# A change to a kernel

A Trainium2 kernel in raw Bass. Each change is traced through the code before it is run; then its result is given, and at the end why.

## The inputs

From the reference program:

~~~python
D_MODEL = 1024
BATCH = 1
SEQ = 512
DEPTH = 1
CHUNK = 64
N_META = 16
D_CONV = D_MODEL // 4
CONV_WIDTH = 31
N_Q_HEADS = 8
N_KV_HEADS = 2
HEAD_DIM = 64
D_ATTN = N_Q_HEADS * HEAD_DIM
D_KV = N_KV_HEADS * HEAD_DIM
WINDOW = 128
N_PREV_CHUNKS = WINDOW // CHUNK - 1
N_HGRN_HEADS = 4
HGRN_DIM = 64
D_HGRN = N_HGRN_HEADS * HGRN_DIM
D_MIX = D_CONV + D_ATTN + D_HGRN
IN_SPLITS = (2 * D_CONV, D_ATTN, D_KV, D_KV, D_HGRN, D_HGRN, D_HGRN, D_HGRN)
D_IN_PROJ = 2 * D_CONV + D_ATTN + 2 * D_KV + 4 * D_HGRN
N_GROUPS = 4
EXPERTS_PER_GROUP = 8
N_EXPERTS = N_GROUPS * EXPERTS_PER_GROUP
TOP_K = 2
D_EXPERT = D_MODEL // 4
EPS = 1e-6
kernel_name = "hymba_chunked_conv_swa_hgrn2_hmoe"
_drawn_inputs = setup_inputs
def setup_inputs(seed: int = 0) -> dict:
    key = jax.random.key(seed)
    ks = jax.random.split(key, 24)
    def n(k, shape, scale):
        return scale * jax.random.normal(k, shape, jnp.float32)
    return {
        "x": n(ks[0], (BATCH, SEQ, D_MODEL), 1.0),
        "meta_tokens": n(ks[1], (N_META, D_MODEL), 1.0),
        "mix_norm": 1.0 + n(ks[2], (DEPTH, D_MODEL), 0.02),
        "w_in": n(ks[3], (DEPTH, D_MODEL, D_IN_PROJ), D_MODEL ** -0.5),
        "conv_dw_w": n(ks[4], (DEPTH, CONV_WIDTH, D_CONV), CONV_WIDTH ** -0.5),
        "conv_dw_b": n(ks[5], (DEPTH, D_CONV), 0.02),
        "conv_ln_g": 1.0 + n(ks[6], (DEPTH, D_CONV), 0.02),
        "conv_ln_b": n(ks[7], (DEPTH, D_CONV), 0.02),
        "attn_sinks": n(ks[8], (DEPTH, N_Q_HEADS), 0.5),
        "hgrn_lb_logits": n(ks[9], (DEPTH, D_HGRN), 0.5),
        "hgrn_norm_g": 1.0 + n(ks[10], (DEPTH, D_HGRN), 0.02),
        "w_out": n(ks[11], (DEPTH, D_MIX, D_MODEL), D_MIX ** -0.5),
        "ffn_norm": 1.0 + n(ks[12], (DEPTH, D_MODEL), 0.02),
        "w_router_group": n(ks[13], (DEPTH, D_MODEL, N_GROUPS), D_MODEL ** -0.5),
        "b_router_group": n(ks[14], (DEPTH, N_GROUPS), 0.01),
        "w_router_expert": n(ks[15], (DEPTH, D_MODEL, N_EXPERTS), D_MODEL ** -0.5),
        "b_router_expert": n(ks[16], (DEPTH, N_EXPERTS), 0.01),
        "w_exp_gate": n(ks[17], (DEPTH, N_EXPERTS, D_MODEL, D_EXPERT), D_MODEL ** -0.5),
        "w_exp_up": n(ks[18], (DEPTH, N_EXPERTS, D_MODEL, D_EXPERT), D_MODEL ** -0.5),
        "w_exp_down": n(ks[19], (DEPTH, N_EXPERTS, D_EXPERT, D_MODEL), D_EXPERT ** -0.5),
        "final_norm": 1.0 + n(ks[20], (D_MODEL,), 0.02),
    }
def setup_inputs(seed=0):
    import zlib
    import numpy as np
    out = dict(_drawn_inputs(seed))
    spreads = {}
    factors = {'conv_ln_g': 9.369,
     'conv_ln_b': 3.949,
     'attn_sinks': 15.319,
     'hgrn_norm_g': 11.845,
     'b_router_group': 11.442,
     'b_router_expert': 12.745,
     'final_norm': 8.67,
     'ffn_norm': 2.673}
    for name, (base, spread) in spreads.items():
        noise = np.random.default_rng([zlib.crc32(name.encode()), seed]).standard_normal(out[name].shape)
        drawn = base * np.exp(spread * noise) if base else spread * noise
        out[name] = __import__('jax').numpy.asarray(drawn.astype(out[name].dtype))
    for name, factor in factors.items():
        out[name] = (out[name] * factor).astype(out[name].dtype)
    return out
~~~

## The kernel

This version passes the check below. Parts that the changes do not touch are left out, as marked.

~~~python
import numpy as np
import concourse.bass as bass
from concourse import mybir
from collections import namedtuple
from contextlib import ExitStack
F32 = mybir.dt.float32
I32 = mybir.dt.int32
U32 = mybir.dt.uint32
ALU = mybir.AluOpType
ACT = mybir.ActivationFunctionType
AX = mybir.AxisListType.X
P = 128
D = 1024
KT = D // P
SEQ = 512
NT = SEQ // P
META = 16
# ... lines 18 to 20 left out
HD = 64
# ... lines 22 to 26 left out
BC = 64
XS = 2
RING = 7
SLOTS = 4
HELD = RING - SLOTS
HEAVY, MID = 4, 10
AT_MID = RING + HEAVY
AT_LIGHT = AT_MID + MID - HELD
LIGHT = NE - AT_LIGHT
MID_COL = HEAVY
# ... lines 37 to 40 left out
ET = NT - 1
# ... lines 42 to 48 left out
ROWS_A, ROWS_B = 64, 32
def rest_row(n):
    return ROWS_B * n
def rows_plan():
    first = [("early", c, [(2 * c + n, ROWS_A * n, ROWS_A) for n in range(2)]) for c in range(EARLY)]
    rest = [("picked", AT_REST + c, [(p, rest_row(n), ROWS_B) for n, p in enumerate(ps)]) for c, ps in enumerate(REST)]
    heavy = [("late", p - RING, [(p, 0, 64), (p, 64, 64)]) for p in range(RING, AT_MID)]
    mids = [*range(SLOTS, RING), *range(AT_MID, AT_LIGHT)]
    mid = [("late", MID_COL + m // 2, [(p, 64 * n, 64) for n, p in enumerate(mids[m:m + 2])]) for m in range(0, MID, 2)]
# ... lines 58 to 64 stand in the diff
ORDER = [(0, 0), (0, 1), (1, 0), (1, 1), (2, 0), (1, 2), (1, 3), (2, 1)]
ORDER += [(i, n) for i in range(AT_ONCE, len(PLAN)) for n in range(len(PLAN[i][2]))]
assert sorted(ORDER) == [(i, n) for i, c in enumerate(PLAN) for n in range(len(c[2]))]
# ... lines 68 to 73 left out
BLOCKS = []
# ... lines 75 to 81 left out
TURNED_IN.update({END_OF[i - 1]: i for i in range(AT_ONCE, len(PLAN))})
assert all(b < min(n for n, k in enumerate(BLOCKS) if k.i == i) and (i < 2 or b > END_OF[i - 2]) for b, i in TURNED_IN.items())
KIND = [k for k, _, _ in PLAN]
# ... lines 85 to 90 stand in the diff
GATHERED = [i for i, k in enumerate(KIND) if k != "picked"]
PICKED = KIND.index("picked")
def buffer_of(i):
    return GATHERED.index(i) % XS
# ... lines 95 to 103 left out
K_ID = 0
# ... lines 105 to 108 left out
K_MEAN = K_TRI + P
# ... lines 110 to 125 left out
EDGE = META + 2 * P
# ... lines 127 to 142 left out
        same = s // (2 * h) == t // (2 * h)
# ... lines 144 to 161 left out
def trunk(nc, x, w_in, attn_sinks, w_out, ffn_norm, w_router_group, b_router_group, w_router_expert,
          b_router_expert, final_norm, w_exp, turned, params, table, normed, expert_out, resid, out):
    ctx = ExitStack()
    with ctx:
        def sb(name, shape, dt=F32, of=ctx):
# ... lines 167 to 174 stand in the diff
        cst = sb("cst", [P, K_ALL])
        cols = sb("cols", [P, 78 + KT])
# ... lines 177 to 179 left out
        gathered = sb("gathered", [P, D])[:, :]
# ... lines 181 to 183 left out
        area_m = sb("area_m", [P, KT * SEQ])
        area_g = sb("area_g", [P, KT * D_IN])
        at = [0]
# ... lines 187 to 193 left out
        xr = [kept[:, j * D:(j + 1) * D] for j in range(NT - 1)] + [xs[:, NT - 1, :]]
# ... lines 195 to 225 left out
        at[0] = KT * D_IN - (4 * SEQ + 2 * NT * KW + NT * P + P + KT)
# ... lines 227 to 240 left out
        at[0] = K_DEAD
        fold = cut(cst, NG + NE)
        at[0] = K_DEAD + KT * (NG + NE)
        h_low = cut(cst, 4 * P).rearrange("p (k t) -> p k t", k=4)
        gain = area_h[:, 3 * D:4 * D]
        gain_out = gain
# ... lines 247 to 252 left out
        at[0] = 7 * KT * DE
# ... lines 254 to 273 left out
        ident = cst[:, K_ID:K_ID + P]
        eps = cst[:, K_EPS:K_EPS + 1]
        one = cst[:, K_ONE:K_ONE + 1]
        ss, rstd = stat[:, 0:5], stat[:, 5:10]
        d_cst, d_rest, d_par, d_sink = sem("d_cst"), sem("d_rest"), sem("d_par"), sem("d_sink")
        d_x = [sem(f"d_x{j}") for j in range(NT)]
        d_win = [sem(f"d_win{i}") for i in range(7)]
# ... lines 281 to 298 left out
        slot_of = [area_w[:, PIECE * 3:PIECE * 6], area_w[:, PIECE * 6:PIECE * 9], area_g[:, 0:PIECE * 3],
                   area_g[:, PIECE * 3:PIECE * 6], area_g[:, PIECE * 6:PIECE * 9], area_w[:, 0:PIECE * 3]]
        down_of_slot = [a[:, 0:PIECE] for a in slot_of] + [area_h[:, 0:PIECE]]
# ... lines 302 to 307 stand in the diff
        x_picked = xg[0]
        assert PIECE == 2 * D and XS == 2
        xT = [area_m[:, i * KT * P:(i + 1) * KT * P].rearrange("p (k c) -> p k c", k=KT) for i in range(2)]
        yb = [area_m[:, 2 * KT * P + i * D:2 * KT * P + (i + 1) * D] for i in range(2)]
        sg, ab, aT = (cst[:, K_MEAN + i * P:K_MEAN + (i + 1) * P] for i in range(3))
        ye = [a[:, 0:NT * D].rearrange("p (j d) -> p j d", j=NT) for a in (slot_of[5], slot_of[4])]
        at[0] = 0
# ... lines 315 to 319 left out
        slot_is = gain_out.rearrange("p (k j c) -> p k j c", k=2, j=NT)
# ... lines 321 to 324 left out
        at[0] = SEQ
        early_val, early_of = (cut(area_m, 2 * ET * SLOTS).rearrange("p (k j n) -> p k j n", k=2, j=ET) for _ in range(2))
        at[0] = 0
# ... lines 328 to 330 left out
        at[0] = 10
        gm, m1, m2, gsum, wd = (cut(stat, NT) for _ in range(5))
        gexp = cut(stat, NT * NG).rearrange("p (j n) -> p j n", j=NT)
        at[0] = K_DEAD + KT * NR + 4 * P
# ... lines 335 to 341 left out
        at[0] = K_RESET + P
        both = cut(cst, NT * NE).rearrange("p (j n) -> p j n", j=NT)
# ... lines 344 to 346 left out
        at[0] = NT * D
        falling, code, code_last, cap = (cut(area_h, NE) for _ in range(4))
        assert at[0] <= KT * (META + SEQ)
        at[0] = K_DEAD
# ... lines 351 to 355 left out
        w12, unplaced, in_last, in_spare, w_rest, w_last, w_spare = \
# ... lines 357 to 361 left out
        rest_is = cut(cst, len(REST[0]) * ROWS_B)
        n_extra = cut(cst, NE).bitcast(I32)
        word, rk, cq, rq, bq, fq, over_by, over_blk, beyond, low_q, high_q, odd_col, from_end = \
            (cut(cst, 2 * NT).bitcast(I32).rearrange("p (k j) -> p k j", k=2) for _ in range(13))
# ... lines 366 to 372 stand in the diff
        logits = sem("logits"); by_half_made = sem("by_half_made"); by_half_out = sem("by_half_out"); wdiff = sem("wdiff"); wexp = sem("wexp")
        wr_ready = sem("wr_ready"); counts = sem("counts"); order_in = sem("order_in"); ordered = sem("ordered")
        tables = sem("tables"); picks = sem("picks"); ranks = sem("ranks"); match = sem("match"); slots = sem("slots"); routed = sem("routed"); rest_in = sem("rest_in")
        d_gu = [sem(f"d_gu{i}") for i in range(RING)]; d_dn = [sem(f"d_dn{i}") for i in range(RING)]; d_spill = sem("d_spill")
        d_xg = [sem(f"d_xg{i}") for i in range(XS)]; d_sc = [sem(f"d_sc{i}") for i in range(2)]
        xT_made = sem("xT_made"); xT_lo = sem("xT_lo"); xT_hi = sem("xT_hi")
        gu_done = sem("gu_done"); sg_ready = sem("sg_ready"); act_ready = sem("act_ready")
        aT_made = sem("aT_made"); aT_ready = sem("aT_ready"); dn_done = sem("dn_done"); y_lo = sem("y_lo"); y_hi = sem("y_hi")
        nstep = sem("nstep"); diag_ready = sem("diag_ready"); first_sum = sem("first_sum")
        d_fill = sem("d_fill"); mix_made = sem("mix_made"); mix_turned = sem("mix_turned"); mix_ready = sem("mix_ready"); mixed = sem("mixed")
# ... lines 383 to 386 left out
        summed = sem("summed"); ostat = sem("ostat"); o_ready = sem("o_ready"); d_out = sem("d_out")
# ... lines 388 to 501 left out
            def step(ins):
                an[0] += 1
                ins.then_inc(a_step, 1)
                act.wait_ge(a_step, an[0])
# ... lines 506 to 723 left out
        def mixer_vector(dve):
            vn = [0]
            def step(ins):
                vn[0] += 1
                ins.then_inc(v_step, 1)
                dve.wait_ge(v_step, vn[0])
# ... lines 730 to 1290 left out
            def spares():
# ... lines 1292 to 1302 left out
                mark(V.tensor_tensor(w_spare, w12, in_spare, ALU.mult))
                step(V.tensor_tensor(w_last, w12, in_last, ALU.mult))
# ... lines 1305 to 1318 stand in the diff
            T = nc.tensor
            pe.wait_ge(gate_w, 1)
            for _ in range(3):
                T.matmul(bank[7][:, 0:2 * P], warm[:, 0:P], warm[:, P:3 * P], start=True, stop=True)
            for k in range(KT):
                pe.wait_ge(d_x[k // 2], 16)
# ... lines 1325 to 1344 left out
            def fast_part(n, o):
# ... lines 1346 to 1350 left out
                if o == P1:
                    pe.wait_ge(d_win[LOAD_OF["q" if n[0] == "q" else n]], 16)
                    w, h, out_b = w_lo[:, :, one], h_lo[:, :, first:EDGE], acc[0][:, first:EDGE]
                elif o == P6:
                    pe.wait_ge(hT_v, KT + 3)
                    pe.wait_ge(sums_ready, 4 * f + 4)
                    w, h, out_b = w_parts[f][:, 1], tw2[:, :, first:EDGE], acc[1][:, first:EDGE]
                elif o == P5:
                    if f == 0:
                        pe.wait_ge(evac, taken("k"))
                    w, h, out_b = w_parts[f][:, 0], tw1, acc[2][:, META:EDGE]
                elif o == P2:
                    pe.wait_ge(first_copied, f + 1)
                    w, h, out_b = w_hi[:, :, one], h_hi[:, :, first:EDGE], acc[0][:, first:EDGE]
                elif o == P7:
                    pe.wait_ge(hT_v, KT + 5)
                    pe.wait_ge(parts_added, added_count(n, U2))
                    w, h, out_b = w_lo[:, :, two], tw3, acc[1][:, META:EDGE]
                elif o == P3:
                    pe.wait_ge(parts_added, added_count(n, S15))
                    w, h, out_b = w_parts[f][:, 2], h_hi[:, :, EDGE:], acc[2][:, META:EDGE]
                else:
                    pe.wait_ge(parts_added, added_count(n, C22))
                    w, h, out_b = w_hi[:, :, two], tw4[:, :, first:EDGE], acc[1][:, first:EDGE]
# ... lines 1375 to 1639 left out
        def mixer_gpsimd(pool):
# ... lines 1641 to 1649 left out
            Q.dma_start(gain, ffn_norm[0:1, :].to_broadcast([P, D])).then_inc(d_gain, 16)
            for j in range(ET):
# ... lines 1652 to 1664 stand in the diff
                ins = T.transpose(bank[2 + k // 4][:, (k % 4) * P:(k % 4 + 1) * P], cols_of[:, k, :], ident)
            return ins
        def gate_up(T, out_b, x, slot, ks):
            for k in ks:
# ... lines 1669 to 1672 left out
        def gate_up_small(T, out_b, x, slot, ks):
            for k in ks:
                for q in range(4):
                    ins = T.matmul(out_b[q * 32:(q + 1) * 32, 0:P], x[:, k, :],
                                   w_gate_up[slot][:, q // 2, k, q % 2 * P:(q % 2 + 1) * P], start=(k == 0), stop=(k == KT - 1),
                                   tile_position=(0, q * 32))
# ... lines 1679 to 1686 stand in the diff
                    ins = T.matmul(out_b[n * BC:(n + 1) * BC, :], aT[:, f * BC:(f + 1) * BC],
                                   w_down[slot][:, f, n * 512:(n + 1) * 512], start=(f == 0), stop=(f == 1))
            return ins
        def down_small(T, out_b, slot):
            for f in range(2):
                for n in range(4):
                    ins = T.matmul(out_b[n * 32:(n + 1) * 32, 0:256], aT[:, f * 32:(f + 1) * 32],
                                   w_down[slot][:, f, n * 256:(n + 1) * 256], start=(f == 0), stop=(f == 1),
                                   tile_position=(0, n * 32))
# ... lines 1696 to 1706 left out
        def sent(i):
            return 16 * (i // 2 + 1)
        def sent_in_all(u):
# ... lines 1710 to 1719 stand in the diff
            def expert_at(s_):
                e = sp.value_load(tab[0:1, 1 + MORE + USE[s_]:2 + MORE + USE[s_]], min_val=0, max_val=NE - 1)
                return lambda w: w[bass.ds(e, 1)].rearrange("a p n -> (a p) n")
            def gate_up_again(s_, of):
                sp.wait_ge(gu_done, LAST_OF[s_ - RING] + 1)
                load_gate_up(sp, of, s_ % RING, d_gu[s_ % RING])
            def down_again(s_, of):
                sp.wait_ge(dn_done, LAST_OF[s_ - RING] + 1)
# ... lines 1728 to 1742 left out
            with sp.If(more > 0):
                sp.wait_ge(o_ready, NT + 1)
# ... lines 1745 to 1751 left out
                sp.wait_ge(m_free, more + 1)
# ... lines 1753 to 1760 stand in the diff
        def experts_scalar(act, weights):
            A_ = nc.scalar
            def x_half(i):
                act.wait_ge(xT_made, i + 1)
                A_.activation(xT_half(i, 0), bank_half(0)[:, :, 0:rows_of(i)], ACT.Copy).then_inc(xT_lo, 1)
            def x_halves(i):
                x_half(i)
                A_.activation(xT_half(i, 1), bank_half(1)[:, :, 0:rows_of(i)], ACT.Copy).then_inc(xT_hi, 1)
# ... lines 1769 to 1775 stand in the diff
                if k.opens and k.i == 1:
                    act.wait_ge(routed, 2)
                if k.size == BC:
                    A_.activation(y_part(yb[k.i % 2], k.row, 0), src[0:BC, :], ACT.Copy).then_inc(y_lo, 1)
                    A_.activation(y_part(yb[k.i % 2], k.row, 1), src[BC:P, :], ACT.Copy).then_inc(y_hi, 1)
                else:
                    for q in range(4):
                        ins = A_.activation(y_quarter(yb[k.i % 2], k.row, q), src[q * 32:(q + 1) * 32, 0:256], ACT.Copy)
                        if q % 2 == 1:
                            ins.then_inc(y_lo if q == 1 else y_hi, 1)
            def rows_taken():
                act.wait_ge(xT_made, 1)
                for h in range(2):
                    act.wait_ge(picked_rows, h + 1)
                    A_.activation(x_picked[:, h * 512:(h + 1) * 512], bank[2 + h][:, :], ACT.Copy).then_inc(rows_picked, 1)
            def silu_of(b_):
                act.wait_ge(gu_done, b_ + 1)
                if b_ >= 1:
                    act.wait_ge(act_ready, b_)
# ... lines 1795 to 1801 stand in the diff
                if k.opens and k.i >= 2:
                    act.wait_ge(d_sc[k.i % 2], sent(k.i - 2))
                src = bank[5 + b_ % 2]
                if k.size == BC:
                    A_.activation(y_part(yb[k.i % 2], k.row, 0), src[0:BC, :], ACT.Copy).then_inc(y_lo, 1)
                else:
                    A_.activation(y_quarter(yb[k.i % 2], k.row, 0), src[0:32, 0:256], ACT.Copy)
                    A_.activation(y_quarter(yb[k.i % 2], k.row, 1), src[32:64, 0:256], ACT.Copy).then_inc(y_lo, 1)
            x_halves(0)
            weights()
            for b_ in range(OWN):
# ... lines 1813 to 1819 left out
                else:
                    if b_ in TURNED_IN:
                        (x_halves if ahead else x_half)(TURNED_IN[b_])
# ... lines 1823 to 1847 stand in the diff
                    A_.activation(xT_half(0, 0), bank_half(0), ACT.Copy).then_inc(m_xTr, 1)
                    act.wait_ge(m_gu, m + 1)
                    A_.activation(sg, bank[0][:, 0:P], ACT.Silu).then_inc(m_sg, 1)
                    act.wait_ge(m_down, m + 1)
# ... lines 1852 to 1858 stand in the diff
        def experts_vector(dve, sort_in, order, experts, words, places, index, spare_in, spares, last_rows, last_rows_turned, gain_taken):
            V = nc.vector
            def x_half(i):
                dve.wait_ge(xT_made, i + 1)
                V.tensor_copy(xT_half(i, 1), bank_half(1)[:, :, 0:rows_of(i)]).then_inc(xT_hi, 1)
# ... lines 1864 to 1870 stand in the diff
                    dve.wait_ge(aT_made, b_)
# ... lines 1872 to 1878 stand in the diff
                if k.opens and k.i >= 2:
                    dve.wait_ge(d_sc[k.i % 2], sent(k.i - 2))
                src = bank[5 + b_ % 2]
                if k.size == BC:
                    V.tensor_copy(y_part(yb[k.i % 2], k.row, 1), src[BC:P, :]).then_inc(y_hi, 1)
                else:
                    V.tensor_copy(y_quarter(yb[k.i % 2], k.row, 2), src[64:96, 0:256])
                    V.tensor_copy(y_quarter(yb[k.i % 2], k.row, 3), src[96:128, 0:256]).then_inc(y_hi, 1)
            def row_weights():
# ... lines 1888 to 1893 stand in the diff
            words()
            experts()
            gated(1)
# ... lines 1897 to 1902 left out
            for b_ in range(AHEAD, OWN):
# ... lines 1904 to 1906 left out
                gated(b_)
# ... lines 1908 to 1969 stand in the diff
                    dve.wait_ge(m_sg, m + 1)
                    V.tensor_tensor(ab, sg, bank[0][:, P:2 * P], ALU.mult).then_inc(m_act, 1)
                    dve.wait_ge(m_aT, m + 1)
                    V.tensor_copy(aT, bank[4][:, 0:P]).then_inc(m_aTr, 1)
                    dve.wait_ge(m_down, m + 1)
                    V.tensor_copy(y_part(yb[0], 0, 1), bank[5][BC:P, :]).then_inc(m_yhi, 1)
                dve.wait_ge(summed, NT)
# ... lines 1977 to 1983 stand in the diff
            def counts_of():
# ... lines 1985 to 2015 left out
            def x_turn(i):
                pe.wait_ge(xT_lo, i)
                pe.wait_ge(xT_hi, i)
                if KIND[i] == "picked":
                    pe.wait_ge(rows_picked, 2)
                    turn_x(T, x_picked).then_inc(xT_made, 1)
# ... lines 2022 to 2082 stand in the diff
                k = BLOCKS[b_]
                if k.opens:
                    pe.wait_ge(xT_lo, k.i + 1)
                    pe.wait_ge(xT_hi, k.i + 1)
                if b_ >= 2:
                    pe.wait_ge(act_ready, b_ - 1)
                pe.wait_ge(d_gu[k.s % RING], gate_up_loads(k.s))
                gate_up_of(b_, range(KT // 2))
            def gate_up_second(b_):
                gate_up_of(b_, range(KT // 2, KT)).then_inc(gu_done, 1)
            for b_ in range(OWN):
# ... lines 2094 to 2112 left out
                    expert_list()
                if b_ >= 1:
# ... lines 2115 to 2142 stand in the diff
                pe.wait_ge(summed, NT)
                with pe.Fori(0, more) as m:
# ... lines 2145 to 2149 left out
                    gate_up(T, bank[0], xT[0][:, :, 0:BC], 0, range(KT)).then_inc(m_gu, 1)
# ... lines 2151 to 2155 left out
        def experts_gpsimd(pool):
            Q = nc.gpsimd
            def index_of(i, early, late_):
                kind, c, _ = PLAN[i]
# ... lines 2160 to 2223 left out
        def _(sp):
# ... lines 2225 to 2227 left out
        def _(act):
# ... lines 2229 to 2272 left out
    expert_out = nc.dram_tensor("expert_out", (2 * SEQ, D), F32, kind="Internal").ap()
    out = nc.dram_tensor("out_0", (1, SEQ, D), F32, kind="ExternalOutput").ap()
    resid = nc.dram_tensor("resid", (SEQ, D), F32, kind="Internal").ap()
# ... lines 2276 to 2278 left out
~~~

## The check

Each version is built for the chip and then run in the instruction-level simulator with its race detector on. The run must end, and the outputs must be finite and agree with the reference within bounds. A version can fail by a data race, a semaphore race, a deadlock, NaN or inf, wrong values, a read of memory that it has not written, or a refusal by the build. The simulator fills memory that was never written with NaN and refuses most reads of bytes that still belong to an earlier tile.

## Change 1, to the kernel above

~~~diff
--- before.py
+++ after.py
@@ -58,7 +58,7 @@
     light = [("late", LIGHT_COL + m // 4, [(p, 32 * n, 32) for n, p in enumerate(range(AT_LIGHT + m, min(AT_LIGHT + m + 4, NE)))])
              for m in range(0, LIGHT, 4)]
     plan = [first[0], rest[0], first[1], mid[0]]
-    plan += [mid[1], light[0], heavy[0], heavy[1], light[1], heavy[2], mid[2], heavy[3], mid[3], mid[4], light[3], light[2]]
+    plan += [mid[1], light[0], heavy[0], heavy[1], light[1], heavy[2], mid[2], heavy[3], mid[3], mid[4], light[2], light[3]]
     return plan
 PLAN = rows_plan()
 AT_ONCE = 3
@@ -85,6 +85,7 @@
 LAST = len(PLAN) - 1
 LAST_ROWS = max(row + size for _, row, size in PLAN[LAST][2])
 OWN = len(BLOCKS) - len(PLAN[LAST][2])
+assert LAST_ROWS == 2 * ROWS_B and OWN == len(BLOCKS) - 2 and OWN % 2 == 0
 MIX_AT = 18
 GAIN_AT = 32
 GAIN_AFTER = min(i for i, n in enumerate(END_OF) if n >= MIX_AT + NT)
@@ -167,8 +168,8 @@
             return of.enter_context(nc.sbuf_tensor(name, shape, dt))
         def sem(name):
             return ctx.enter_context(nc.semaphore(name))
-        bank_pair = [ctx.enter_context(nc.psum_tensor(f"bank_pair{i}", [P, 1024], F32)) for i in range(4)]
-        bank = [bank_pair[i // 2][:, i % 2 * 512:(i % 2 + 1) * 512] for i in range(8)]
+        bank_quad = [ctx.enter_context(nc.psum_tensor(f"bank_quad{i}", [P, 2048], F32)) for i in range(2)]
+        bank = [bank_quad[i // 4][:, i % 4 * 512:(i % 4 + 1) * 512] for i in range(8)]
         area_w = sb("area_w", [P, KT * D_IN])
         area_x = sb("area_x", [P, NT * D + P])
         w_sums = sb("w_sums", [P, 2 * 3 * KH * P])
@@ -302,6 +303,7 @@
         gate_up_of_slot = [a[:, PIECE:3 * PIECE] for a in slot_of] + [area_x[:, 0:2 * PIECE]]
         w_down = [a.rearrange("p (f n) -> p f n", f=2) for a in down_of_slot]
         w_gate_up = [a.rearrange("p (w k n) -> p w k n", w=2, k=KT) for a in gate_up_of_slot]
+        of_quarter = [gathered[:, n * SEQ:(n + 1) * SEQ] for n in range(2)]
         JUNK = NT * 2 * D
         xf = area_h[:, 0:NT * D].rearrange("p (j d) -> p j d", j=NT)
         xg = [xf[:, 2, :], gathered]
@@ -366,7 +368,7 @@
         row_r = cut(cst, 2 * NT).rearrange("p (k j) -> p k j", k=2)
         assert at[0] <= K_DEAD + KT * NR + 4 * P
         mix_flat = cut(cst, NT * P)
-        mix = mix_flat.rearrange("p (j c) -> p j c", j=NT)
+        mix = mix_flat[:, 0:NT * LAST_ROWS].rearrange("p (j c) -> p j c", j=NT)
         assert at[0] <= K_IOTA
         oproj = sem("oproj"); h2_done = sem("h2_done"); fstat = sem("fstat"); xf_ready = sem("xf_ready")
         d_norm = sem("d_norm"); xfT = sem("xfT"); hfT_a = sem("hfT_a"); hfT_v = sem("hfT_v"); d_rt = sem("d_rt"); d_gain = sem("d_gain")
@@ -1305,14 +1307,14 @@
                 step(V.tensor_tensor(w_rest, w12, w_last, ALU.subtract))
                 step(V.tensor_tensor(w_rest, w_rest, w_spare, ALU.subtract))
             def last_rows(j):
-                step(V.tensor_scalar(mix[:, j, :], slot_is[:, 0, j, :], w_last[:, 0, j:j + 1], None, ALU.mult))
-                V.scalar_tensor_tensor(out=mix[:, j, :], in0=slot_is[:, 1, j, :], scalar=w_last[:, 1, j:j + 1], in1=mix[:, j, :],
+                step(V.tensor_scalar(mix[:, j, :], slot_is[:, 0, j, 0:LAST_ROWS], w_last[:, 0, j:j + 1], None, ALU.mult))
+                V.scalar_tensor_tensor(out=mix[:, j, :], in0=slot_is[:, 1, j, 0:LAST_ROWS], scalar=w_last[:, 1, j:j + 1], in1=mix[:, j, :],
                                        op0=ALU.mult, op1=ALU.add).then_inc(mix_made, 1)
-            def last_rows_turned():
-                dve.wait_ge(mix_turned, 1)
-                V.tensor_copy(mix_flat, bank[7][:, :]).then_inc(mix_ready, 1)
+            def last_rows_turned(n):
+                dve.wait_ge(mix_turned, 3 + n)
+                V.tensor_copy(of_quarter[n], bank[7][:, :]).then_inc(mix_ready, 1)
             def gain_taken(h):
-                dve.wait_ge(mix_turned, 2 + h)
+                dve.wait_ge(mix_turned, 1 + h)
                 V.tensor_copy(gain_out[:, h * 512:(h + 1) * 512], bank[7][:, :]).then_inc(mix_ready, 1)
             return sort_in, order, experts, words, places, index, spare_in, spares, last_rows, last_rows_turned, gain_taken
         def mixer_tensor(pe):
@@ -1652,13 +1654,26 @@
                 pool.wait_ge(xf_ready, j + 1)
                 Q.dma_start(normed[j * P:(j + 1) * P, :], xf[:, j, :]).then_inc(d_norm, 16)
         NB = len(BLOCKS)
-        MIX_BANK = ((2, 3), (1, 6), (7, 0), (4, 5))
         AHEAD_TILE = 1
         BACK = (AHEAD_TILE, 0, 2, 3)
-        total = bank_pair[2][:, :]
-        weight_of = area_x[:, 0:2 * P].rearrange("p (k n) -> p k n", k=2)
+        FINAL = (AHEAD_TILE, 0, 2, 3)
+        QUARTER = D // 4
+        total = [bank_quad[0][:, :].rearrange("p (n c) -> p n c", n=4)[:, :, j * QUARTER:(j + 1) * QUARTER] for j in range(2)]
+        total += [bank_quad[1][:, j * D:(j + 1) * D].rearrange("p (n c) -> p n c", n=4) for j in range(2)]
+        yq = [area_m[:, 2 * KT * P + LAST % 2 * D + n * QUARTER:2 * KT * P + LAST % 2 * D + (n + 1) * QUARTER] for n in range(2)]
+        weight_of = area_x[:, 0:3 * P].rearrange("p (k n) -> p k n", k=3)
+        d_back = [[d_win[j] for j in range(NT)], d_x]
         ROOM_FROM = max(LAST_OF[RING - 1::RING]) + 1
-        SUMS = 2 * ET
+        SUMS = 3
+        assert buffer_of(LAST) == 0
+        def by_quarter(row):
+            return row.rearrange("p (n c) -> p n c", n=4)
+        def gu_bank(b_):
+            return bank[b_ % 2][:, 0:2 * P] if b_ < NB - 1 else bank[7][:, 0:P]
+        def turn_bank(b_):
+            return bank[4] if b_ < NB - 1 else bank[7][:, P:]
+        def down_bank(b_):
+            return bank[5 + b_ % 2] if b_ < NB - 1 else bank[7][:, QUARTER:]
         def turn_x(T, src):
             cols_of = src.rearrange("p (d k) -> p k d", k=KT)
             for k in range(KT):
@@ -1679,8 +1694,8 @@
             return ins
         def turn_act(T):
             return T.transpose(bank[4][:, 0:P], ab, ident)
-        def turn_act_small(T):
-            return T.transpose(bank[4][:, 0:BC], ab[BC:P, :], ident[BC:P, BC:P])
+        def turn_act_small(T, out_b):
+            return T.transpose(out_b[:, 0:BC], ab[BC:P, :], ident[BC:P, BC:P])
         def down(T, out_b, slot):
             for f in range(2):
                 for n in range(2):
@@ -1710,10 +1725,10 @@
             return 16 * len(range(u, LAST, 2))
         def rows_back(queue, with_resid):
             for j in BACK:
-                if with_resid and j == ET:
-                    queue.dma_start(xr[j], resid[j * P:(j + 1) * P, :]).then_inc(d_spill, 16)
+                if with_resid and j == 2:
+                    queue.dma_start(xr[ET], resid[ET * P:, :]).then_inc(d_spill, 16)
                 for k in range(2):
-                    queue.dma_start(ye[k][:, j, :], expert_out[k * SEQ + j * P:k * SEQ + (j + 1) * P, :]).then_inc(d_x[j], 16)
+                    queue.dma_start(ye[k][:, j, :], expert_out[k * SEQ + j * P:k * SEQ + (j + 1) * P, :]).then_inc(d_back[k][j], 16)
         def experts_sync(sp):
             sp.wait_ge(d_fill, 32)
             sp.wait_ge(tables, 1)
@@ -1753,8 +1768,8 @@
                 sp.sem_inc(passed, 1)
                 rows_back(sp, False)
                 sp.wait_ge(o_ready, 2 * (NT + 1))
-            for j in range(NT):
-                sp.wait_ge(o_ready, j + 1)
+            for i, j in enumerate(FINAL):
+                sp.wait_ge(o_ready, i + 1)
                 n = D if j < NT - 1 else D // 2
                 sp.dma_start(out[0, j * P:(j + 1) * P, 0:n], ye[0][:, j, 0:n]).then_inc(d_out, 16)
             sp.wait_ge(d_out, 16 * (NT + 1))
@@ -1769,7 +1784,7 @@
             def act_turned(b_):
                 act.wait_ge(aT_made, b_ + 1)
                 n = 2 * BLOCKS[b_].size
-                A_.activation(aT[:, 0:n], bank[4][:, 0:n], ACT.Copy).then_inc(aT_ready, 1)
+                A_.activation(aT[:, 0:n], turn_bank(b_)[:, 0:n], ACT.Copy).then_inc(aT_ready, 1)
             def y_both(b_):
                 act.wait_ge(dn_done, b_ + 1)
                 k, src = BLOCKS[b_], bank[5 + b_ % 2]
@@ -1795,7 +1810,7 @@
                 if BLOCKS[b_].size == BC:
                     A_.activation(sg, bank[b_ % 2][:, 0:P], ACT.Silu).then_inc(sg_ready, 1)
                 else:
-                    A_.activation(sg[BC:P, :], bank[b_ % 2][0:BC, 0:P], ACT.Silu).then_inc(sg_ready, 1)
+                    A_.activation(sg[BC:P, :], gu_bank(b_)[0:BC, 0:P], ACT.Silu).then_inc(sg_ready, 1)
             def y_out(b_):
                 k = BLOCKS[b_]
                 act.wait_ge(dn_done, b_ + 1)
@@ -1823,25 +1838,31 @@
                     silu_of(b_)
                 if b_ >= 1:
                     (y_both if ahead else y_out)(b_ - 1)
-            for b_ in range(OWN, NB):
-                y_out(b_ - 1)
-                silu_of(b_)
+            def y_quarters(b_):
+                act.wait_ge(dn_done, b_ + 1)
+                if b_ == OWN:
+                    act.wait_ge(d_sc[LAST % 2], sent(LAST - 2))
+                A_.activation(yq[b_ - OWN], down_bank(b_)[:, 0:QUARTER], ACT.Copy).then_inc(y_lo, 1)
+            y_out(OWN - 1)
+            silu_of(OWN)
+            y_quarters(OWN)
+            silu_of(NB - 1)
             act_turned(NB - 1)
-            y_both(NB - 1)
+            y_quarters(NB - 1)
             act.wait_ge(tables, 2)
             more = act.value_load(tab[0:1, 0:1], min_val=0, max_val=MORE)
-            def row_stats(j, s, src):
-                A_.activation(area_w[:, JUNK:JUNK + D], src, ACT.Square, accum_out=ss[:, j:j + 1]).then_inc(nstep, 1)
-                act.wait_ge(nstep, s + 2 * j + 1)
+            def row_stats(i, j, src):
+                A_.activation(by_quarter(area_w[:, JUNK:JUNK + D]), src, ACT.Square, accum_out=ss[:, j:j + 1]).then_inc(nstep, 1)
+                act.wait_ge(nstep, 2 * i + 1)
                 A_.activation(rstd[:, j:j + 1], ss[:, j:j + 1], ACT.Ln, bias=eps, scale=1.0 / D).then_inc(nstep, 1)
-                act.wait_ge(nstep, s + 2 * j + 2)
+                act.wait_ge(nstep, 2 * i + 2)
                 A_.activation(rstd[:, j:j + 1], rstd[:, j:j + 1], ACT.Exp, scale=-0.5).then_inc(ostat, 1)
             act.preload_act_table_set("natural_log_exp_and_others")
-            for j in range(ET):
-                act.wait_ge(summed, j + 1)
-                row_stats(j, 0, xr[j])
-            act.wait_ge(mixed, 2 * ET + 1)
-            row_stats(ET, 0, total)
+            for i, j in enumerate(FINAL[:ET]):
+                act.wait_ge(summed, i + 1)
+                row_stats(i, j, by_quarter(xr[j]))
+            act.wait_ge(mixed, 3)
+            row_stats(ET, ET, total[ET])
             with act.If(more > 0):
                 with act.Fori(0, more) as m:
                     act.wait_ge(m_xT, m + 1)
@@ -1852,7 +1873,7 @@
                     A_.activation(y_part(yb[0], 0, 0), bank[5][0:BC, :], ACT.Copy).then_inc(m_ylo, 1)
                 act.wait_ge(first_sum, SUMS + 2 * NT)
                 for j in range(NT):
-                    row_stats(j, 2 * NT, xr[j])
+                    row_stats(NT + j, j, by_quarter(xr[j]))
                 act.wait_ge(o_ready, 2 * (NT + 1))
             act.wait_ge(o_ready, NT + 1)
             act.dma_start(out[0, ET * P:, D // 2:], ye[0][:, ET, D // 2:]).then_inc(d_out, 16)
@@ -1864,7 +1885,7 @@
             def act_turned(b_):
                 dve.wait_ge(aT_made, b_ + 1)
                 n = 2 * BLOCKS[b_].size
-                V.tensor_copy(aT[:, 0:n], bank[4][:, 0:n]).then_inc(aT_ready, 1)
+                V.tensor_copy(aT[:, 0:n], turn_bank(b_)[:, 0:n]).then_inc(aT_ready, 1)
             def gated(b_):
                 dve.wait_ge(sg_ready, b_ + 1)
                 if b_ >= 1:
@@ -1872,7 +1893,7 @@
                 if BLOCKS[b_].size == BC:
                     V.tensor_tensor(ab, sg, bank[b_ % 2][:, P:2 * P], ALU.mult).then_inc(act_ready, 1)
                 else:
-                    V.tensor_tensor(ab[BC:P, :], sg[BC:P, :], bank[b_ % 2][BC:P, 0:P], ALU.mult).then_inc(act_ready, 1)
+                    V.tensor_tensor(ab[BC:P, :], sg[BC:P, :], gu_bank(b_)[BC:P, 0:P], ALU.mult).then_inc(act_ready, 1)
             def y_out(b_):
                 k = BLOCKS[b_]
                 dve.wait_ge(dn_done, b_ + 1)
@@ -1888,6 +1909,7 @@
                 dve.wait_ge(gu_done, ROOM_FROM)
                 for k in range(2):
                     V.tensor_scalar(weight_of[:, k, :], ident, w_rest[:, k, ET:ET + 1], None, ALU.mult).then_inc(diag_ready, 1)
+                V.tensor_scalar(weight_of[:, 2, :], ident, w_rest[:, 0, 2:3], None, ALU.mult).then_inc(diag_ready, 1)
             sort_in()
             gated(0)
             order()
@@ -1908,62 +1930,65 @@
                 y_out(b_ - 1)
                 if MIX_AT <= b_ < MIX_AT + NT:
                     last_rows(b_ - MIX_AT)
-                if b_ == MIX_AT + NT + 1:
-                    last_rows_turned()
+                if b_ == OWN - 2:
+                    last_rows_turned(0)
                 if GAIN_AT < b_ <= GAIN_AT + 2:
                     gain_taken(b_ - 1 - GAIN_AT)
             dve.wait_ge(tables, 2)
             more = dve.value_load(tab[0:1, 0:1], min_val=0, max_val=MORE)
-            for b_ in range(OWN, NB):
-                act_turned(b_ - 1)
-                y_out(b_ - 1)
-                gated(b_)
-                if b_ == NB - 2:
-                    row_weights()
+            act_turned(OWN - 1)
+            y_out(OWN - 1)
+            gated(OWN)
+            row_weights()
+            last_rows_turned(1)
+            act_turned(OWN)
+            gated(NB - 1)
             def rows_ahead(j):
-                dve.wait_ge(d_x[j], 16 + 32)
                 for k in range(2):
+                    dve.wait_ge(d_back[k][j], 32)
                     V.scalar_tensor_tensor(out=xr[j], in0=ye[k][:, j, :], scalar=w_rest[:, k, j:j + 1], in1=xr[j],
                                            op0=ALU.mult, op1=ALU.add).then_inc(first_sum, 1)
                     dve.wait_ge(first_sum, k + 1)
             def last_added(j):
-                dve.wait_ge(mixed, 2 * j + 2)
-                for n in range(2):
-                    h = slice(n * 512, (n + 1) * 512)
-                    ins = V.tensor_tensor(xr[j][:, h], bank[MIX_BANK[j][n]][:, :], xr[j][:, h], ALU.add)
-                ins.then_inc(summed, 1)
+                dve.wait_ge(mixed, 1)
+                V.tensor_tensor(by_quarter(xr[j]), total[j], by_quarter(xr[j]), ALU.add).then_inc(summed, 1)
             def token_sums(j):
-                dve.wait_ge(d_x[j], 16 + 32)
-                for n in range(2):
-                    dve.wait_ge(mixed, 2 * j + n + 1)
-                    h = slice(n * 512, (n + 1) * 512)
-                    V.scalar_tensor_tensor(out=xr[j][:, h], in0=ye[0][:, j, h], scalar=w_rest[:, 0, j:j + 1],
-                                           in1=bank[MIX_BANK[j][n]][:, :], op0=ALU.mult, op1=ALU.add).then_inc(first_sum, 1)
-                dve.wait_ge(first_sum, 4 if j == 0 else 2 * ET)
+                dve.wait_ge(d_back[0][j], 32)
+                dve.wait_ge(mixed, 1)
+                V.scalar_tensor_tensor(out=by_quarter(xr[j]), in0=by_quarter(ye[0][:, j, :]), scalar=w_rest[:, 0, j:j + 1],
+                                       in1=total[j], op0=ALU.mult, op1=ALU.add).then_inc(first_sum, 1)
+                dve.wait_ge(d_back[1][j], 32)
+                dve.wait_ge(first_sum, SUMS)
                 V.scalar_tensor_tensor(out=xr[j], in0=ye[1][:, j, :], scalar=w_rest[:, 1, j:j + 1], in1=xr[j],
                                        op0=ALU.mult, op1=ALU.add).then_inc(summed, 1)
+            def second_added(j):
+                dve.wait_ge(d_back[1][j], 32)
+                dve.wait_ge(mixed, 2)
+                V.scalar_tensor_tensor(out=by_quarter(xr[j]), in0=by_quarter(ye[1][:, j, :]), scalar=w_rest[:, 1, j:j + 1],
+                                       in1=total[j], op0=ALU.mult, op1=ALU.add).then_inc(summed, 1)
             def spare_rows(j):
-                dve.wait_ge(d_x[j], 16 + 32 + 32)
                 for k in range(2):
+                    dve.wait_ge(d_back[k][j], 16 + 16 + 16)
                     V.scalar_tensor_tensor(out=xr[j], in0=ye[k][:, j, :], scalar=w_spare[:, k, j:j + 1], in1=xr[j],
                                            op0=ALU.mult, op1=ALU.add).then_inc(first_sum, 1)
                     dve.wait_ge(first_sum, SUMS + 2 * j + k + 1)
-            def row_norm(j, s, src):
-                if j == s == 0:
-                    dve.wait_ge(mix_ready, 3)
-                dve.wait_ge(ostat, s + j + 1)
-                for c in [slice(0, D)] if j < NT - 1 else [slice(0, D // 2), slice(D // 2, D)]:
-                    V.scalar_tensor_tensor(out=ye[0][:, j, c], in0=src[:, c], scalar=rstd[:, j:j + 1], in1=gain_out[:, c],
-                                           op0=ALU.mult, op1=ALU.mult).then_inc(o_ready, 1)
+            def row_norm(i, j, src):
+                if i == 0:
+                    dve.wait_ge(mix_ready, 2)
+                dve.wait_ge(ostat, i + 1)
+                for c in [slice(0, 4)] if j < NT - 1 else [slice(0, 2), slice(2, 4)]:
+                    V.scalar_tensor_tensor(out=by_quarter(ye[0][:, j, :])[:, c], in0=src[:, c], scalar=rstd[:, j:j + 1],
+                                           in1=by_quarter(gain_out)[:, c], op0=ALU.mult, op1=ALU.mult).then_inc(o_ready, 1)
             rows_ahead(AHEAD_TILE)
+            last_added(AHEAD_TILE)
             token_sums(0)
-            last_added(AHEAD_TILE)
-            token_sums(2)
-            for j in range(ET):
-                row_norm(j, 0, xr[j])
-            row_norm(ET, 0, total)
+            row_norm(0, AHEAD_TILE, by_quarter(xr[AHEAD_TILE]))
+            second_added(2)
+            row_norm(1, 0, by_quarter(xr[0]))
+            row_norm(2, 2, by_quarter(xr[2]))
+            row_norm(ET, ET, total[ET])
             with dve.If(more > 0):
-                V.tensor_copy(xr[ET], total).then_inc(summed, 1)
+                V.tensor_copy(by_quarter(xr[ET]), total[ET]).then_inc(summed, 1)
                 with dve.Fori(0, more) as m:
                     dve.wait_ge(m_xT, m + 1)
                     V.tensor_copy(xT_half(0, 1), bank_half(1)).then_inc(m_xTr, 1)
@@ -1977,7 +2002,7 @@
                 for j in range(NT):
                     spare_rows(j)
                 for j in range(NT):
-                    row_norm(j, NT, xr[j])
+                    row_norm(NT + j, j, by_quarter(xr[j]))
         def experts_tensor(pe):
             T = nc.tensor
             tri, ones = cst[:, K_TRI:K_TRI + P], cst[:, K_ONE:K_ONE + P]
@@ -2022,61 +2047,94 @@
                 else:
                     pe.wait_ge(d_xg[buffer_of(i)], 16 * gathers_to(i))
                     turn_x(T, xg[buffer_of(i)]).then_inc(xT_made, 1)
-            def last_rows_turned():
+            def last_rows_turned(n):
                 pe.wait_ge(mix_made, NT)
+                pe.wait_ge(mix_ready, 2 + n)
                 for j in range(NT):
-                    ins = T.transpose(bank[7][:, j * P:(j + 1) * P], mix[:, j, :], ident)
+                    for q in range(4):
+                        ins = T.matmul(bank[7][q * 32:(q + 1) * 32, j * P:(j + 1) * P], mix[:, j, n * 32:(n + 1) * 32], ident,
+                                       start=True, stop=True, tile_position=(0, q * 32))
                 ins.then_inc(mix_turned, 1)
             def gain_spread(h):
                 pe.wait_ge(d_gain, 32)
-                pe.wait_ge(mix_ready, 1 + h)
+                pe.wait_ge(mix_ready, h)
                 T.matmul(bank[7][:, :], cst[0:1, K_ONE:K_ONE + P], gain_out[0:1, h * 512:(h + 1) * 512],
                          start=True, stop=True).then_inc(mix_turned, 1)
-            def resid_in(j, halves=range(2)):
-                for n in halves:
-                    T.matmul(bank[MIX_BANK[j][n]][:, :], ident, xr[j][:, n * 512:(n + 1) * 512], start=True, stop=False)
-            def keep_warm(n, width):
-                for _ in range(n):
-                    T.matmul(bank[2][:, 0:width], ident, cst[:, 0:width], start=True, stop=True)
-            def last_rows():
+            def resid_in(j, h, start):
+                T.matmul(bank_of(j, h), ident, xr[j][:, h * 512:(h + 1) * 512], start=start, stop=False)
+            def resid_quarter(q):
+                T.matmul(total[0][:, q, :], ident, by_quarter(xr[0])[:, q, :], start=True, stop=False)
+            def last_rows(n, j, q, start=False, stop=False):
+                p = slice(q * 32, (q + 1) * 32)
+                return T.matmul(total[j][:, q, :], of_quarter[n][p, j * P:(j + 1) * P], yq[n][p, :],
+                                start=start, stop=stop, tile_position=(q * 32, 0))
+            def bank_of(j, h):
+                return bank[2 * j + h][:, :]
+            def rows_of_choice(k, j, weight, stop):
+                for h in range(2):
+                    ins = T.matmul(bank_of(j, h), weight, ye[k][:, j, h * 512:(h + 1) * 512], start=False, stop=stop)
+                return ins
+            def rows_before_last():
+                last_rows(0, 2, 0)
+                last_rows(0, 3, 1, start=True)
+                last_rows(0, 2, 2)
+                for q in range(4):
+                    last_rows(0, 0, q)
+                last_rows(0, 3, 0)
+                last_rows(0, 2, 1)
+                last_rows(0, 2, 3)
+            def rows_of_last():
+                last_rows(1, 2, 0)
+                last_rows(1, 3, 1)
+                last_rows(1, 2, 2)
+                last_rows(0, 3, 3, start=True)
+                last_rows(1, 0, 0)
+                last_rows(1, 0, 1)
+                last_rows(1, 0, 2)
+                last_rows(1, 3, 3)
+                last_rows(1, 3, 0)
+                last_rows(1, 2, 1)
+                last_rows(1, 1, 2, stop=True)
+                last_rows(1, 2, 3)
+                last_rows(1, 1, 0, stop=True)
+                last_rows(1, 1, 1, stop=True)
+                last_rows(0, 3, 2)
+                last_rows(1, 0, 3)
+                last_rows(1, 3, 2)
+                last_rows(1, 1, 3, stop=True).then_inc(mixed, 1)
+            def last_sums():
                 pe.wait_ge(y_lo, NB)
-                pe.wait_ge(y_hi, NB)
-                for j in range(NT):
-                    for n in range(2):
-                        ins = T.matmul(bank[MIX_BANK[j][n]][:, :], mix_flat[0:LAST_ROWS, j * P:(j + 1) * P],
-                                       yb[LAST % 2][0:LAST_ROWS, n * 512:(n + 1) * 512], start=j in (AHEAD_TILE, ET), stop=j < ET)
-                        if j < ET:
-                            ins.then_inc(mixed, 1)
+                rows_of_last()
                 pe.wait_ge(d_spill, 32)
-                for n in range(2):
-                    T.matmul(bank[MIX_BANK[ET][n]][:, :], ident, xr[ET][:, n * 512:(n + 1) * 512], start=False, stop=False)
-                pe.wait_ge(diag_ready, 2)
-                pe.wait_ge(d_x[ET], 16 + 32)
-                for k in range(2):
-                    for n in range(2):
-                        ins = T.matmul(bank[MIX_BANK[ET][n]][:, :], weight_of[:, k, :], ye[k][:, ET, n * 512:(n + 1) * 512],
-                                       start=False, stop=k == 1)
-                ins.then_inc(mixed, 1)
+                for h in range(2):
+                    resid_in(ET, h, False)
+                pe.wait_ge(diag_ready, 3)
+                pe.wait_ge(d_back[0][2], 32)
+                rows_of_choice(0, 2, weight_of[:, 2, :], True).then_inc(mixed, 1)
+                pe.wait_ge(d_back[0][ET], 32)
+                rows_of_choice(0, ET, weight_of[:, 0, :], False)
+                pe.wait_ge(d_back[1][ET], 32)
+                rows_of_choice(1, ET, weight_of[:, 1, :], True).then_inc(mixed, 1)
             def x_of(k):
                 return xT[k.i % 2][:, :, k.row:k.row + k.size]
             def gate_up_of(b_, ks):
                 k = BLOCKS[b_]
                 f = gate_up if k.size == BC else gate_up_small
-                return f(T, bank[b_ % 2], x_of(k), k.s % RING, ks)
+                return f(T, gu_bank(b_), x_of(k), k.s % RING, ks)
             def act_turn(b_):
                 pe.wait_ge(act_ready, b_ + 1)
                 if b_ >= 1:
                     pe.wait_ge(aT_ready, b_)
-                (turn_act(T) if BLOCKS[b_].size == BC else turn_act_small(T)).then_inc(aT_made, 1)
+                (turn_act(T) if BLOCKS[b_].size == BC else turn_act_small(T, turn_bank(b_))).then_inc(aT_made, 1)
             def out_of(b_):
                 k = BLOCKS[b_]
                 pe.wait_ge(aT_ready, b_ + 1)
                 pe.wait_ge(d_dn[k.s % RING], 16 * (k.s // RING + 1))
-                if b_ >= 2:
+                if 2 <= b_ < NB - 1:
                     pe.wait_ge(y_lo, b_ - 1)
                     pe.wait_ge(y_hi, b_ - 1)
                 f = down if k.size == BC else down_small
-                f(T, bank[5 + b_ % 2], k.s % RING).then_inc(dn_done, 1)
+                f(T, down_bank(b_), k.s % RING).then_inc(dn_done, 1)
             def gate_up_loads(s_):
                 return 16 * (s_ // RING + (2 if s_ % RING == 5 else 1))
             def gate_up_first(b_):
@@ -2115,28 +2173,35 @@
                     out_of(b_ - 1)
                 if b_ == 2:
                     slot_lists()
-                if b_ == MIX_AT + NT:
-                    last_rows_turned()
+                if b_ in (OWN - 3, OWN - 1):
+                    last_rows_turned((b_ - OWN + 3) // 2)
                 if GAIN_AT <= b_ < GAIN_AT + 2:
                     gain_spread(b_ - GAIN_AT)
-            for b_ in range(OWN, NB):
-                if b_ == NB - 2:
-                    pe.wait_ge(xT_lo, len(PLAN))
-                    pe.wait_ge(xT_hi, len(PLAN))
-                    resid_in(0, [1])
-                act_turn(b_ - 1)
-                out_of(b_ - 1)
-                if b_ == NB - 1:
-                    pe.wait_ge(mix_ready, 3)
-                    resid_in(2)
-                gate_up_first(b_)
-                gate_up_second(b_)
-            keep_warm(2, 64)
+            act_turn(OWN - 1)
+            out_of(OWN - 1)
+            pe.wait_ge(xT_lo, len(PLAN))
+            pe.wait_ge(xT_hi, len(PLAN))
+            for q in range(1, 4):
+                resid_quarter(q)
+            gate_up_first(OWN)
+            gate_up_second(OWN)
+            act_turn(OWN)
+            out_of(OWN)
+            resid_quarter(0)
+            pe.wait_ge(y_hi, OWN)
+            pe.wait_ge(aT_ready, OWN + 1)
+            resid_in(2, 0, True)
+            pe.wait_ge(y_lo, OWN + 1)
+            resid_in(2, 1, True)
+            rows_before_last()
+            pe.wait_ge(mix_ready, 4)
+            gate_up_first(NB - 1)
+            gate_up_second(NB - 1)
+            for q in range(4):
+                last_rows(0, 1, q)
             act_turn(NB - 1)
-            keep_warm(1, 64)
             out_of(NB - 1)
-            resid_in(0, [0])
-            last_rows()
+            last_sums()
             pe.wait_ge(tables, 2)
             more = pe.value_load(tab[0:1, 0:1], min_val=0, max_val=MORE)
             with pe.If(more > 0):
~~~

### Trace

1. Hunks in order.
 - The plan swaps `light[2]` and `light[3]`; an assert is added on `LAST_ROWS` and `OWN`.
 - Four PSUM pairs become two quads.
 - `of_quarter` is laid in `gathered`; `mix` narrows to `LAST_ROWS`.
 - `last_rows_turned(n)` and `gain_taken` get new `mix_turned` thresholds.
 - `total`, `yq`, `weight_of` (3 parts), `d_back`, `gu_bank`, `turn_bank` and `down_bank` are new or changed.
 - Read-back uses `d_back` per choice; the output follows `FINAL`.
 - ScalarE gets `y_quarters` and reordered statistics; VectorE gets new sums.
 - TensorE gets quarter matmuls in 32-row tiles and a rewritten tail.

2. Plan numbers. `AT_LIGHT` = 11+10-3 = 18 and `LIGHT` = 14, so the light groups hold 4, 4, 4 and 2 experts. The last tile is `light[3]`, with two blocks of 32 rows, so `LAST_ROWS` = 64. Blocks: 4 early, 4 picked, 10 mid, 8 heavy, 14 light = 40. Hence `OWN` = 38, which is even, and `LAST` = 15. Of 15 gathered tiles the last has index 14, so buffer 0. The new asserts hold. How `in_last` selects the last column is left out.

3. Does the bank 7 handshake close? TensorE: `gain_spread` at blocks 32 and 33 gives `mix_turned` 1 and 2, and `last_rows_turned` at 35 and 37 gives 3 and 4. VectorE: `gain_taken` at 33 and 34 waits 1 and 2; `last_rows_turned(0)` at 36 waits 3; `(1)` in the tail waits 4. TensorE waits `mix_ready` 0, 1, 2, 3 before its four writes, then 4 before the last gate/up into bank 7. No write meets an unread value, and no cycle appears.

4. Is `of_quarter` in `gathered` free? `gathered` is `xg[1]`, last used by tile 14, whose turn runs at block 33 (`END_OF[13]`). The VectorE copy waits on a TensorE matmul issued at block 35, and tile 15 gathers into `xg[0]`. `of_quarter[0]` is covered by `mix_ready` 3, which TensorE waited for at block 37; `of_quarter[1]` by 4.

5. Tail walk, blocks 38 and 39.
 - TensorE `act_turn(37)` needs `act_ready` 38, made inside the VectorE loop. `out_of(37)` needs `aT_ready` 38, from VectorE `act_turned(37)`.
 - Block 38 uses bank 0, turn bank 4 and down bank 5. `out_of(38)` needs `aT_ready` 39; VectorE reaches it after `row_weights` and `last_rows_turned(1)`, both already satisfiable.
 - `y_quarters(38)` waits `sent(13)` = 112, which is 7 scatters of odd tiles 1 to 13.
 - Block 39 keeps gate/up, transpose and down in bank 7. `act_turn(39)` follows `act_ready` 40, `out_of(39)` follows `aT_ready` 40 from ScalarE, and `y_lo` reaches 40 = `NB`.
 The skipped `y_lo`/`y_hi` wait in `out_of(39)` guarded bank 6, which that block no longer writes. No deadlock.

6. Are the banks free before their sums start? Banks 1 to 3 take `resid_quarter` after block 37's gate and after both `xT` counts reach 16. Bank 0 follows `act_ready` 39, bank 4 `aT_ready` 39, bank 5 `y_lo` 39. Bank 6 held block 37's output, read under `y_hi` 38 and `y_lo` 38. Bank 7 starts only after `y_lo` 40. Each reader is waited for.

7. Do start flags destroy sums? The Trainium skill's PSUM page says a `first_mm` matmul clears the bits of the whole bank on its quadrants, and that a later matmul without it overwrites clear columns. Banks 0 to 3: the single start is `resid_quarter` in columns 0:256; `total[1]` in 256:512 then overwrites at n=0 and adds at n=1. Banks 4 and 5 start with `resid_in(2, h, True)`. Bank 6 starts at `(0,3,1)` and `(0,3,0)` overwrites; bank 7 starts at `(0,3,3)` and `(0,3,2)` overwrites. Every (n, j, q) occurs exactly once. In banks 0 to 3 `(1,1,q)` with stop comes after `(1,0,q)`.

8. Can row tiles collide in one bank? The PSUM page warns that two different row tiles must not write one bank at once. Bank 4 gets q=0, then q=1; bank 5 gets q=2, then q=3; bank 6 q=1, then q=0; bank 7 q=3, then q=2. In `rows_of_last`, `(1,2,0)` on tile 0 is followed by `(1,0,0)` on tile 0 before `(1,2,1)` on tile 1. Likewise `(1,3,1)` precedes `(1,0,1)` before `(1,3,0)`; `(1,2,2)` precedes `(1,0,2)` before `(1,2,3)`; `(1,3,3)` precedes `(1,2,3)` before `(0,3,2)`. Each former user's row tile has been reused in between, so with in-order completion the earlier write is out of the array. `rows_before_last` has the same spacing, with the `(0,0,q)` group between.

9. Arithmetic. `down_small` puts output quarter q of row r at partition 32q+r, and the new matmul against `ident` replicates the mixing weights at 32q+r. Tile 0 gets residual plus last rows in PSUM and both choices on VectorE; tile 1 the residual and choices in `xr[1]`, then `total[1]`; tile 2 choice 0 through `weight_of[:, 2]` and choice 1 on VectorE; tile 3 everything in PSUM. Each term enters once.

10. Counts at the end. `first_sum`: 2 from `rows_ahead`, 1 from `token_sums`, so `SUMS` = 3. `mixed` is 1, 2, 3. `summed` is 1, 2, 3 for tiles 1, 0, 2, matching `FINAL`. `o_ready` reaches 5 = `NT + 1`. `d_back[1]` is `d_x`, base 16, so 32 and 48 follow. `d_back[0]` uses `d_win[0..3]`; the printed wait shows 16 per load, though the loads are left out.

11. Do engines meet in a bank at the end? After `mixed` 1 VectorE reads banks 0 to 3 while TensorE writes 4 to 7. After `mixed` 2 it reads 4 and 5 while TensorE writes 6 and 7. ScalarE reads 6 and 7 after `mixed` 3, and VectorE follows through `ostat`. No pair overlaps.

12. Operands and space. Two PSUM tensors of 8 KiB per partition fill the same 16 KiB as before. Each VectorE sum has at most one PSUM tensor input. `weight_of` grows to 384 columns of `area_x`, below `xr[ET]`, and is written after slot 6's last gate/up. `yq` sits in `yb[1]`, behind the scatter wait.

13. Forecast: nothing printed leads to a failure. The riskiest new access is the row-tiled accumulation into shared banks, closed by the interleaved order and by `pe.wait_ge(y_lo, NB)`. Residual doubt lies in the left-out selection of the last column and the `d_win` base counts.

Verdict before the run: it passes the check (chance of passing: 77 in 100).

### Result

The version failed with a data race.

~~~text
PsumBankConflict: PSUM bank conflict (core 0): PE WRITE(bank_quad1) and the earlier PE WRITE(bank_quad1) both use PSUM bank 6, partitions 0-31, and nothing orders them: the earlier instruction is PE instruction #2258 and engine PE is only synchronized with PE instructions through #2253. PSUM collision: two Tensor Engine matmuls from different row tiles (stationary operands at SBUF partitions 32 and 0, tiling mode 32x128) write the same PSUM bank quadrant (partitions 0-127 and 0-127) without ordering. The PE array runs different row tiles of one tiling mode concurrently; on trn2 this is NRT error 1004 (PSUM_COLLISION) at 4 or more fp32 columns per matmul and silently wrong sums at 1-2 columns.
Prior Instruction I-5715 :  PE Matmult out=[dt.float32@bank_quad1_set+1280:[[2048, 128], [1, 256]]] in=[dt.float32@area_m_set+134144:[[4096, 32], [1, 256]], dt.float32@gathered_set+33152:[[1024, 32], [1, 128]]] start_tensor_calc=True stop_tensor_calc=False tile_size=(32, 128) tile_position=(32, 0) 
Current Instruction I-5721 :  PE Matmult out=[dt.float32@bank_quad1_set+1024:[[2048, 128], [1, 256]]] in=[dt.float32@area_m_set+3072:[[4096, 32], [1, 256]], dt.float32@gathered_set+384:[[1024, 32], [1, 128]]] start_tensor_calc=False stop_tensor_calc=False tile_size=(32, 128) tile_position=(0, 0) 
~~~

## Trying a fix

The earlier write is `last_rows(0, 3, 1, start=True)`: row tile 32, bank 6 columns 256:512. The current write, six matmuls later, is `last_rows(0, 3, 0)`: row tile 0, columns 0:256. The last wait, `pe.wait_ge(y_lo, OWN + 1)`, orders TensorE only through #2253, the end of `out_of(OWN)`; the earlier write is #2258. Step 8 took the reuse of row tile 32 by `last_rows(0, 0, 1)` as ordering, but no completion is waited for. Laying `total[2]` and `total[3]` two quarters to a bank set this off. Banks 4 and 5 repeat it here, banks 4 to 7 in `rows_of_last`. The repair here puts a completion wait between the row tiles of each function. `mix_turned`, at 4, can carry both; moving quarters would mix tiles 2 and 3 in banks read separately.

~~~diff
--- before.py
+++ after.py
@@ -2078,7 +2078,8 @@
                 last_rows(0, 2, 0)
                 last_rows(0, 3, 1, start=True)
-                last_rows(0, 2, 2)
+                last_rows(0, 2, 2).then_inc(mix_turned, 1)
                 for q in range(4):
                     last_rows(0, 0, q)
+                pe.wait_ge(mix_turned, 5)
                 last_rows(0, 3, 0)
                 last_rows(0, 2, 1)
@@ -2092,5 +2093,6 @@
                 last_rows(1, 0, 1)
                 last_rows(1, 0, 2)
-                last_rows(1, 3, 3)
+                last_rows(1, 3, 3).then_inc(mix_turned, 1)
+                pe.wait_ge(mix_turned, 6)
                 last_rows(1, 3, 0)
                 last_rows(1, 2, 1)
~~~

Count 5 covers the first writes of banks 4, 5 and 6; count 6 covers those of banks 4 to 7, including both row-tile-96 writes of bank 7. `y_lo` at `NB` orders the two functions. VectorE's wait for 4 precedes the new increments through `aT_ready` 39, so it stays sound. Each awaited matmul is already issued, so no cycle arises. What remains is a later fault hidden by this one, perhaps in the left-out `d_win` counts. Chance of passing: 79 in 100.

The patched version passed the check.

The run confirms that two completion waits, at counts 5 and 6 of `mix_turned`, are enough for the check; the patched version was not run on a chip. The patch cures the fault, since the earlier writes are really waited for. All sums and the bank layout stay. `last_rows(0, 3, 2)` inherits its order from the second wait, placed earlier than that write needs. Neither wait was tested alone. The forecast's doubt about `d_win` rested on left-out lines.

## Why change 1 failed

The deciding rule is in the message and in the Trainium skill's PSUM page: different row tiles may not write one bank at the same time, and software must synchronise them. Queue order is not taken as that synchronisation; a completion count is. Before the change `LAST_ROWS` was 128, so each mixing matmul used the whole array and no two of them stood on different row tiles.

Whether a chip would collide here is unclear: the skill measures the error for such writes, but five matmuls separate this pair, and no chip run is shown.

The trace in hindsight. Step 8 asked the right question and closed it wrongly: "Each former user's row tile has been reused in between, so with in-order completion the earlier write is out of the array." It then dismissed `rows_before_last`, where the reported pair stands, with "the same spacing".

In-order completion does not stop writes of different row tiles overlapping; the TensorE page describes them running concurrently. The PSUM page, cited in that very step, leaves the ordering to software. Listing the waits between the two writes would have shown none.

Step 13 repeated the error, adding `pe.wait_ge(y_lo, NB)`; that wait is in `last_sums`, issued after all of `rows_before_last`. It orders the two functions of the patched version against each other, but no pair inside either. The counts in step 3 hold against the printed lines.

To carry over. When matmuls on different row tiles of one tiling mode write the same quadrant of one PSUM bank, look between the two writes for a semaphore wait that covers the completion of the earlier one, or for an explicit drain. One wait may serve several such pairs; matmuls issued in between do not count as one.
